# Gating of the convolution branch, Strassen order of the last mix group, and scheduling of its transposes and part loads

A Trainium2 kernel in Tile, reviewed for correctness before it was run.

## The reference

~~~python
import jax, jax.numpy as jnp
from jax import lax
import numpy as np
D_MODEL = 2048
BATCH = 1
SEQ = 512
DEPTH = 1
CONV_WIDTH = D_MODEL // 2
CONV_K = 3
HEAD_DIM = 128
ATTN_WIDTH = D_MODEL // 2
N_HEADS = ATTN_WIDTH // HEAD_DIM
D_FF = 4 * D_MODEL
BLOCK_Q = 128
EPS = 1e-6
SPLIT_SIZES = (CONV_WIDTH, CONV_WIDTH, CONV_WIDTH,
               ATTN_WIDTH, ATTN_WIDTH, ATTN_WIDTH,
               N_HEADS, D_MODEL, D_MODEL)
IN_COLS = sum(SPLIT_SIZES)
SPLIT_POINTS = tuple(int(v) for v in np.cumsum(SPLIT_SIZES)[:-1])
kernel_name = "hybrid_conv_fox_gated_block"
def rmsnorm(x, g):
    xf = x.astype(jnp.float32)
    y = xf * lax.rsqrt(jnp.mean(xf * xf, axis=-1, keepdims=True) + EPS)
    return (y * g.astype(jnp.float32)).astype(x.dtype)
def causal_dwconv(u, w):
    s = u.shape[1]
    up = jnp.pad(u, ((0, 0), (CONV_K - 1, 0), (0, 0)))
    y = w[0] * up[:, 0:s, :]
    for j in range(1, CONV_K):
        y = y + w[j] * up[:, j:j + s, :]
    return y
def forgetting_attention(q, k, v, log_f):
    b, s, h, d = q.shape
    nb = s // BLOCK_Q
    c = jnp.cumsum(log_f, axis=1).transpose(0, 2, 1)
    qh = q.transpose(0, 2, 1, 3)
    kh = k.transpose(0, 2, 1, 3)
    vh = v.transpose(0, 2, 1, 3)
    scale = float(d) ** -0.5
    q_blocks = qh.reshape(b, h, nb, BLOCK_Q, d).transpose(2, 0, 1, 3, 4)
    c_blocks = c.reshape(b, h, nb, BLOCK_Q).transpose(2, 0, 1, 3)
    k_pos = jnp.arange(s)
    def one_block(args):
        qb, cb, i = args
        logits = jnp.einsum('bhqd,bhkd->bhqk', qb, kh).astype(jnp.float32) * scale
        logits = logits + cb[..., :, None] - c[..., None, :]
        q_pos = i * BLOCK_Q + jnp.arange(BLOCK_Q)
        causal = k_pos[None, :] <= q_pos[:, None]
        logits = jnp.where(causal, logits, -jnp.inf)
        p = jax.nn.softmax(logits, axis=-1)
        return jnp.einsum('bhqk,bhkd->bhqd', p.astype(vh.dtype), vh)
    out = lax.map(one_block, (q_blocks, c_blocks, jnp.arange(nb)))
    return out.transpose(1, 0, 3, 2, 4).reshape(b, s, h * d)
def setup_inputs(seed: int = 0) -> dict:
    key = jax.random.key(seed)
    ks = jax.random.split(key, 14)
    nrm = jax.random.normal
    x = nrm(ks[0], (BATCH, SEQ, D_MODEL), jnp.float32)
    g_mix = 1.0 + 0.02 * nrm(ks[1], (DEPTH, D_MODEL), jnp.float32)
    w_in = nrm(ks[2], (DEPTH, D_MODEL, IN_COLS), jnp.float32) * D_MODEL ** -0.5
    b_f = 2.0 + 0.5 * nrm(ks[3], (DEPTH, N_HEADS), jnp.float32)
    b_gate = 0.02 * nrm(ks[4], (DEPTH, 2 * D_MODEL), jnp.float32)
    conv_w = nrm(ks[5], (DEPTH, CONV_K, CONV_WIDTH), jnp.float32) * CONV_K ** -0.5
    w_conv_out = nrm(ks[6], (DEPTH, CONV_WIDTH, D_MODEL), jnp.float32) * CONV_WIDTH ** -0.5
    w_attn_out = nrm(ks[7], (DEPTH, ATTN_WIDTH, D_MODEL), jnp.float32) * ATTN_WIDTH ** -0.5
    w_mix_out = nrm(ks[8], (DEPTH, D_MODEL, D_MODEL), jnp.float32) * D_MODEL ** -0.5
    g_mlp = 1.0 + 0.02 * nrm(ks[9], (DEPTH, D_MODEL), jnp.float32)
    w_ff1 = nrm(ks[10], (DEPTH, D_MODEL, D_FF), jnp.float32) * D_MODEL ** -0.5
    w_ff2 = nrm(ks[11], (DEPTH, D_FF, D_MODEL), jnp.float32) * D_FF ** -0.5
    g_final = 1.0 + 0.02 * nrm(ks[12], (D_MODEL,), jnp.float32)
    return {"x": x, "g_mix": g_mix, "w_in": w_in, "b_f": b_f, "b_gate": b_gate,
            "conv_w": conv_w, "w_conv_out": w_conv_out, "w_attn_out": w_attn_out,
            "w_mix_out": w_mix_out, "g_mlp": g_mlp, "w_ff1": w_ff1, "w_ff2": w_ff2,
            "g_final": g_final}
def reference(x, g_mix, w_in, b_f, b_gate, conv_w, w_conv_out, w_attn_out,
              w_mix_out, g_mlp, w_ff1, w_ff2, g_final):
    b, s, _ = x.shape
    for l in range(DEPTH):
        h = rmsnorm(x, g_mix[l])
        z = jnp.einsum('bsd,dc->bsc', h, w_in[l])
        cb, cc, cv, q, k, v, f_logit, gate_c, gate_a = jnp.split(z, SPLIT_POINTS, axis=-1)
        conv_y = cb * causal_dwconv(cc * cv, conv_w[l])
        conv_branch = jnp.einsum('bsc,cd->bsd', conv_y, w_conv_out[l])
        log_f = jax.nn.log_sigmoid(f_logit.astype(jnp.float32) + b_f[l].astype(jnp.float32))
        attn = forgetting_attention(q.reshape(b, s, N_HEADS, HEAD_DIM),
                                    k.reshape(b, s, N_HEADS, HEAD_DIM),
                                    v.reshape(b, s, N_HEADS, HEAD_DIM), log_f)
        attn_branch = jnp.einsum('bsc,cd->bsd', attn, w_attn_out[l])
        gc = jax.nn.sigmoid(gate_c + b_gate[l, :D_MODEL])
        ga = jax.nn.sigmoid(gate_a + b_gate[l, D_MODEL:])
        merged = gc * conv_branch + ga * attn_branch
        x = x + jnp.einsum('bsd,de->bse', merged, w_mix_out[l])
        h = rmsnorm(x, g_mlp[l])
        u = jnp.square(jax.nn.relu(jnp.einsum('bsd,df->bsf', h, w_ff1[l])))
        x = x + jnp.einsum('bsf,fd->bsd', u, w_ff2[l])
    return rmsnorm(x, g_final)
_drawn_inputs = setup_inputs
def setup_inputs(seed=0):
    import zlib
    import numpy as np
    out = dict(_drawn_inputs(seed))
    spreads = {}
    factors = {'g_mix': 2.867, 'b_gate': 8.0, 'g_mlp': 11.716, 'g_final': 8.474}
    for name, (base, spread) in spreads.items():
        noise = np.random.default_rng([zlib.crc32(name.encode()), seed]).standard_normal(out[name].shape)
        drawn = base * np.exp(spread * noise) if base else spread * noise
        out[name] = __import__('jax').numpy.asarray(drawn.astype(out[name].dtype))
    for name, factor in factors.items():
        out[name] = (out[name] * factor).astype(out[name].dtype)
    return out
~~~

## The kernel before

This version passed the check below.

Parts that the change does not touch are left out, as marked.

~~~python
from contextlib import ExitStack
import concourse.bass as bass
import concourse.tile as tile
from concourse import mybir
from concourse._compat import with_exitstack
from concourse.masks import make_identity
F32 = mybir.dt.float32
F32R = mybir.dt.float32r
BF16 = mybir.dt.bfloat16
AF = mybir.ActivationFunctionType
ALU = mybir.AluOpType
AX = mybir.AxisListType
P = 128
S = 512
D = 2048
KT = D // P
NT = S // P
HS = S // 2
CW = D // 2
CT = CW // P
AW = D // 2
NH = AW // P
DFF = 4 * D
EPS = 1e-6
NEG = -1.0e30
COL_K, COL_Q = 3 * CW + AW, 3 * CW
COL_AV = 3 * CW + 2 * AW
COL_F = COL_AV + AW
COL_GC = COL_F + NH
COL_GA = COL_GC + D
VW = AW // 4
V1W = (AW // 2 + NH) // 2
QSCALE = float(P) ** -0.5
WBUF, SHIFT, PAD = 33 * 64, 16, 16
ORDER = ("A11", "A12", "S4", "S2", "S3", "S1", "A22")
PLACE = {"A11": 0, "A12": 1, "S4": 2, "S2": 3, "S1": 4, "S3": 5, "A22": 6}
@with_exitstack
def tile_hybrid_block(ctx: ExitStack, tc, x, g_mix, w_in, b_f, b_gate, conv_w, w_conv_out,
# ... lines 39 to 43 left out
    const = ctx.enter_context(tc.tile_pool(name="const", bufs=1))
    stat = ctx.enter_context(tc.tile_pool(name="stat", bufs=2))
    main = ctx.enter_context(tc.tile_pool(name="main", bufs=1))
    pp = ExitStack()
    psum = pp.enter_context(tc.tile_pool(name="psum", bufs=1, space=bass.MemoryType.PSUM, reuse_waits="tile"))
    dram = ctx.enter_context(tc.tile_pool(name="dram", bufs=1, space=bass.MemoryType.DRAM))
    def phase(name):
        return tc.tile_pool(name=name, bufs=1, reuse_waits="tile")
    def bank(i, name):
        return psum.tile([P, S], F32, tag=f"p{i}", name=name)
    def pair(i, dt, name):
        return main.tile([P, 2, D], dt, tag=f"t{i}", name=name)
    def otile(shape, name, dt=F32):
        return main.tile(shape, dt, tag="o", name=name, bufs=5)
    v_d = dram.tile([NT, P, AW], F32, name="v_d")
    kq_d = dram.tile([2, NH, P, S], F32, name="kq_d")
    z_d = dram.tile([3, CT, P, S], F32, name="z_d")
    g_d = dram.tile([2, KT, P, S], F32, name="g_d")
    ys_d = dram.tile([P, 2, CT // 2, 7, HS], F32, name="ys_d")
    held_d = dram.tile([4, 4, P, S], F32, name="held_d")
    f_d = dram.tile([P, 7, KT // 2 - 2, HS], F32, name="f_d")
    hu_d = dram.tile([5, P, 2, HS], F32, name="hu_d")
    a_d = dram.tile([CT, P, S], F32, name="a_d")
    x1_d = dram.tile([NT, P, D], F32, name="x1_d")
    s_d = [dram.tile([P, 2, 4, 7, HS], F32, name=f"s_d{i}") for i in range(DFF // 1024)]
    warm = const.tile([P, 1], F32, name="warm")
    nc.vector.memset(warm, 0.0)
    nc.scalar.activation(out=warm, in_=warm, func=AF.Square)
    ident = const.tile([P, P], F32, name="ident")
    make_identity(nc, ident)
    mhalf = const.tile([P, 1], F32, name="mhalf")
    nc.gpsimd.memset(mhalf, -0.5)
    NV = 4 * KT + 3 * CT
    cols = const.tile([P, NV], F32, name="cols")
    bf = const.tile([P, NH], F32, name="bf")
    fl = const.tile([P, NT, NH], F32, name="fl")
    gmixT, gmlpT = cols[:, 0:KT], cols[:, KT:2 * KT]
    bgT = cols[:, 2 * KT:4 * KT]
    cwT = cols[:, 4 * KT:]
    def split(src, hi, lo, one=1.0):
        nc.scalar.activation(out=hi, in_=src, func=AF.Copy, scale=one)
        nc.vector.tensor_tensor(out=lo, in0=src, in1=hi.bitcast(F32), op=ALU.subtract)
# ... lines 86 to 89 left out
    def parts(shape, at=0):
        q, w = shape[1:]
        return tuple(main.tile([P, WBUF], F32R, tag=tag, name=tag, bufs=2)[:, at:at + q * w]
                     .rearrange("p (q c) -> p q c", q=q) for tag in ("th", "tl"))
    otile([P, 2, V1W], "lay")
    for i in range(4):
        main.tile([P, KT // 2, V1W], F32, tag=f"x{i}", name="lay")
    main.tile([P, PAD], F32, tag="pad", name="lay")
# ... lines 98 to 100 left out
    for i in range(8):
        bank(i, "lay")
    def mm_cols(ps, Sx, hi, lo, first, extra=None):
        ps = ps[0].rearrange("p (j s) -> p j s", j=2)
        nq = hi.shape[1]
        for part in range(2):
            for q in range(nq):
                Sh, Sl = Sx(q)
                if extra == "first" and part == 0 and q == 0:
                    nc.tensor.matmul(ps[:, 0, :192], hi[:, q, :P], Sh[:, :192], start=True, stop=False,
                                     skip_group_check=True)
                elif extra and extra != "first" and part == 0:
                    extra(q, Sh, hi[:, q, :])
                for j in range(2):
                    o, js = ps[:, j, :], slice(j * P, (j + 1) * P)
                    if part == 0:
                        nc.tensor.matmul(o, hi[:, q, js], Sh, start=first and q == 0 and j == 0, stop=False,
                                         skip_group_check=True)
                        nc.tensor.matmul(o, hi[:, q, js], Sl, start=False, stop=False, skip_group_check=True)
                    else:
                        nc.tensor.matmul(o, lo[:, q, js], Sh, start=False, stop=q == nq - 1, skip_group_check=True)
    def mm_rows(ps, Sx, hi, lo, first, extra=None, blocks=range(2)):
        nq, w = hi.shape[1], hi.shape[2]
        for b in blocks:
            o = ps[b][:, :w] if len(ps) == 2 else ps[0][:, b * w:(b + 1) * w]
            begin = first and (b == 0 or len(ps) == 2)
            ts = slice(b * P, (b + 1) * P)
            for part in range(2):
                for q in range(nq):
                    Sh, Sl = (e[:, ts] for e in Sx(q))
                    if extra == "first" and part == 0 and q == 0 and b == 0:
                        nc.tensor.matmul(o[:, :192], Sh, hi[:, q, :192], start=True, stop=False, skip_group_check=True)
                    if part == 0:
                        nc.tensor.matmul(o, Sh, hi[:, q, :], start=begin and q == 0, stop=False, skip_group_check=True)
                        nc.tensor.matmul(o, Sl, hi[:, q, :], start=False, stop=False, skip_group_check=True)
                    else:
                        nc.tensor.matmul(o, Sh, lo[:, q, :], start=False, stop=q == nq - 1, skip_group_check=True)
    def moving(t):
        return lambda q: (t[:, 0, q, :], t[:, 1, q, :])
    free, later = [0, 1, 2, 3], []
    class Group:
        def __init__(self, view, c1, c2, w, ST, mm, banks, put, scale=1.0, extra={}, after={}):
            self.extra, self.after = extra, after
            self.view, self.cs, self.w, self.ST, self.mm, self.banks = view, (c1, c2), w, ST, mm, banks
            self.put, self.scale, self.at = put, scale, {}
            self.nq = view.shape[0] // (2 * P)
        def load(self, i, j):
            t = main.tile([P, self.nq, self.w], F32, tag=f"x{free[0]}", name=f"x{i}{j}")
            self.at[i, j] = free.pop(0)
            c = self.cs[j]
            src = self.view[:, c:c + self.w].rearrange("(q two p) c -> two p q c", two=2, p=P)
            nc.sync.dma_start(out=t, in_=src[i])
            return t
        def acc(self, which):
            return [bank(i, which) for i in self.banks["abcd".index(which)]]
        def run(self, ps, n, src, first):
            hi, lo = parts([P, self.nq, self.w], SHIFT if self.w == HS else 0)
            split(src, hi, lo)
            if n in self.extra:
                self.mm(ps, self.ST(n), hi, lo, first, self.extra[n])
            else:
                self.mm(ps, self.ST(n), hi, lo, first)
            self.after.get(n, lambda: None)()
        def snap(self, ps, scale=1.0):
            s = otile([P, 2, self.w], "o")
            if len(ps) == 1:
                nc.scalar.activation(out=s, in_=ps[0][:, :2 * self.w].rearrange("p (b c) -> p b c", b=2), func=AF.Copy,
                                     scale=scale)
            else:
                for b in range(2):
                    nc.scalar.activation(out=s[:, b, :], in_=ps[b][:, :self.w], func=AF.Copy, scale=scale)
            return s
        def plus(self, s, ps, scale=1.0):
            if len(ps) == 1:
                pairs = [(s, ps[0][:, :2 * self.w].rearrange("p (b c) -> p b c", b=2))]
            else:
                pairs = [(s[:, b, :], ps[b][:, :self.w]) for b in range(2)]
            for o, p in pairs:
                if scale == 1.0:
                    add(o, p, o)
                else:
                    nc.vector.scalar_tensor_tensor(out=o, in0=p, scalar=scale, in1=o, op0=ALU.mult, op1=ALU.add)
        def done(self, *ij):
            free.append(self.at.pop(ij))
        def head(self, keep=False, between=lambda: None, order=((0, 0), (1, 0)), rows=lambda i: None):
            X = self.X = {}
            for i, ij in enumerate(order):
                X[ij] = self.load(*ij)
                rows(i)
            self.a = self.acc("a")
            self.run(self.a, "A11", X[0, 0], True)
            s1 = self.snap(self.a)
            between()
            b = self.acc("b")
            self.run(b, "A12", X[1, 0], True)
            self.plus(s1, b)
            if not keep:
                self.done(0, 0)
                self.done(1, 0)
            self.put(0, 0, s1)
        def quarters(self, *order):
            X = self.X if self.at else {}
# ... lines 203 to 206 left out
        def tail(self):
            X = self.quarters((0, 1), (1, 1))
            a = self.a
            c = self.acc("c")
            self.run(c, "S4", X[1, 1], True)
            sub(X[0, 0], X[0, 1], X[0, 0])
            sub(X[0, 1], X[1, 1], X[0, 1])
            sub(X[1, 1], X[1, 1], X[0, 0])
            self.run(a, "S2", X[1, 1], False)
            sub(X[1, 0], X[1, 0], X[1, 1])
            self.done(1, 1)
            s2 = self.snap(a)
            while later:
                later.pop(0)()
            d = self.acc("d")
            self.run(d, "S3", X[0, 1], True)
            self.done(0, 1)
            d1 = self.snap(d, self.scale)
            self.run(a, "S1", X[0, 0], False)
            self.done(0, 0)
            s4 = self.snap(a, self.scale)
            add(d1, d1, s4)
            self.put(1, 1, d1)
            self.plus(s4, c, self.scale)
            self.put(0, 1, s4)
            self.run(d, "A22", X[1, 0], False)
            self.done(1, 0)
            self.plus(s2, d)
            self.put(1, 0, s2)
        def tail2(self):
            X = self.quarters((0, 1), (0, 0), (1, 1), (1, 0))
            a = self.a
            sub(X[0, 0], X[0, 1], X[0, 0])
            c = self.acc("c")
            self.run(c, "S1", X[0, 0], True)
            sub(X[0, 1], X[1, 1], X[0, 1])
            d = self.acc("d")
            self.run(d, "S3", X[0, 1], True)
            sub(X[0, 1], X[1, 1], X[0, 0])
            self.done(0, 0)
            d1 = self.snap(d, self.scale)
            self.plus(d1, c, self.scale)
            self.run(a, "S2", X[0, 1], False)
            sub(X[1, 0], X[1, 0], X[0, 1])
            self.done(0, 1)
            s2 = self.snap(a)
            while later:
                later.pop(0)()
            self.plus(d1, a, self.scale)
            self.put(1, 1, d1)
            self.run(c, "S4", X[1, 1], False)
            self.done(1, 1)
            s4 = self.snap(c, self.scale)
            self.plus(s4, a, self.scale)
            self.put(0, 1, s4)
            self.run(d, "A22", X[1, 0], False)
            self.done(1, 0)
            self.plus(s2, d)
            self.put(1, 0, s2)
    def eights(t, w=S):
        return tuple(t[:, e].rearrange("p (k s) -> p k s", s=w) for e in range(2))
    def wchunk(view, k0, c0, slot):
        raw = main.tile([P, 4, S], F32, tag=f"x{slot}", name="raw")
        nc.sync.dma_start(out=raw, in_=view[k0 * P:(k0 + 4) * P, c0:c0 + S].rearrange("(q p) c -> p q c", p=P))
        hi, lo = parts([P, 4, S])
        split(raw, hi, lo)
        return hi, lo
    turns, cycle = [0], [0, 3, 2]
    def slot():
        turns[0] += 1
        return cycle[turns[0] % 3]
    def gemm_t(view, kt, c0, act, banks, consume, order=range(4), between={}):
        ps = [bank(i, "pt") for i in banks]
        for k0 in range(0, kt, 4):
            hi, lo = wchunk(view, k0, c0, slot())
            for j in order:
                js = slice(j * P, (j + 1) * P)
                for q in range(4):
# ... lines 285 to 287 left out
                    nc.tensor.matmul(ps[j], hi[:, q, js], xl, start=False, stop=False)
                    nc.tensor.matmul(ps[j], lo[:, q, js], xh, start=False, stop=k == kt - 1)
                if k0 + 4 == kt:
                    consume(j, ps[j])
            between.get(k0 // 4, lambda: None)()
    def mm3(ps, xh, xl, hi, lo, first, last):
        nc.tensor.matmul(ps, xh, hi, start=first, stop=False)
        nc.tensor.matmul(ps, xh, lo, start=False, stop=False)
        nc.tensor.matmul(ps, xl, hi, start=False, stop=last)
    def gemm_n(view, kt, c0, act, banks, consume, toks=range(NT), between={}):
        ps = {t: bank(i, "pn") for t, i in zip(toks, banks)}
        for k0 in range(0, kt, 4):
            hi, lo = wchunk(view, k0, c0, slot())
            for t in toks:
                for q in range(4):
# ... lines 303 to 307 left out
    def rstd_of(part, both=False):
        v = stat.tile([P, 1], F32, tag="v", name="v")
        nc.vector.tensor_reduce(out=v, in_=part, axis=AX.X, op=ALU.add)
        r = stat.tile([P, 1], F32, tag="r", name="r")
# ... lines 312 to 315 left out
    class Quarters:
        def __init__(self, ph, gT):
# ... lines 318 to 322 left out
            self.h2 = self.quad(ph.tile([P, 2, D], F32, tag="h", name="h2"))
# ... lines 324 to 328 left out
        def tiles(self, n):
            self.ST[n] = self.quad(pair(PLACE[n], F32R, n))
        def put(self, n, src, ts=slice(0, HS), one=1.0):
            split(src[:, :, ts], self.ST[n][:, 0, :, ts], self.ST[n][:, 1, :, ts], one)
        def turn(self, ts, cs, dgs, banks):
            n = S // (P * len(ts))
            out = []
# ... lines 336 to 359 left out
        def sums(self):
            H = self.H
# ... lines 362 to 378 left out
    rows = main.tile([NV, P], F32, tag="x3", name="rows")
# ... lines 380 to 388 left out
    ss1 = const.tile([P, NT, 5], F32, name="ss1")
# ... lines 390 to 393 left out
    dgs = {t: main.tile([P, WBUF], F32, tag="th", name="dg", bufs=2)[:, :P] for t in (1, 0)}
# ... lines 395 to 399 left out
    def factors_of(ts):
        n = len(ts)
        v, r = (stat.tile([P, 2], F32, tag=f"{k}2", name=k) for k in "vr")
# ... lines 403 to 432 left out
    gV0 = Group(w_in, COL_AV, COL_AV + VW, VW, Q1.moving, mm_rows, ((4,), (3,), (6,), (7,)), store_v(0, VW))
    def kq(hp, banks):
        return Group(w_in, COL_K + hp * HS, COL_Q + hp * HS, HS, Q1.moving, mm_cols, banks, store_kq(hp), QSCALE,
                     extra={"S3": "first"})
# ... lines 437 to 459 left out
    def at(name, shape=None, dt=F32):
        return pb.tile(shape or [P, S], dt, tag="at", name=name, bufs=6)
    fa = const.tile([P, NT, NH], F32, name="fa")
# ... lines 463 to 465 left out
    lf = const.tile([P, NT, NH], F32, name="lf")
# ... lines 467 to 480 left out
    cn = const.tile([P, NT, NH], F32, name="cn")
    nc.vector.tensor_scalar(out=cn.rearrange("p t h -> p (t h)"), in0=pcn[:, :NT * NH], scalar1=-1.0, scalar2=None,
                            op0=ALU.mult)
    identb = const.tile([P, P], BF16, name="identb")
    nc.vector.tensor_copy(identb, ident)
    maskb = const.tile([P, P], BF16, name="maskb")
# ... lines 487 to 489 left out
    cparts = pb.tile([96, S], BF16, name="cparts")
# ... lines 491 to 500 left out
    sel = pb.tile([96, NH, P], BF16, name="sel")
# ... lines 502 to 510 left out
    def attend(h):
# ... lines 512 to 517 left out
        for qi in range(NT):
# ... lines 519 to 524 left out
            nm = stat.tile([P, 1], F32, tag="nm", name="nm")
            nc.vector.tensor_reduce(out=nm, in_=sc[:, :n], axis=AX.X, op=ALU.max, negate=True)
            bias = stat.tile([P, 1], F32, tag="bias", name="bias")
# ... lines 528 to 530 left out
            sm = stat.tile([P, 1], F32, tag="sm", name="sm")
            nc.scalar.activation(out=p[:, :n], in_=sc[:, :n], func=AF.Exp, bias=bias, accum_out=sm)
            rs = stat.tile([P, 1], F32, tag="rs", name="rs")
# ... lines 534 to 545 left out
    begin = {(q, k): const.tile([P, 1], F32, name=f"begin{q}{k}") for q in range(CT // 2) for k in range(3)}
    for b in begin.values():
        nc.vector.memset(b, 1.0)
    seen = const.tile([P, 1], F32, name="seen")
# ... lines 550 to 554 left out
    def conv_load(q):
        tiles = []
        for e in range(2):
            t = {n: pq.tile([P, S], F32, tag=f"{n}{e}", name=n) for n in ("cb", "cc", "cv")}
            for k, n in enumerate(("cb", "cc", "cv")):
                nc.gpsimd.dma_start(out=t[n], in_=z_d[k, 2 * q + e])
            t["u"] = pq.tile([P, S + 2], F32, tag=f"u{e}", name="u")
# ... lines 562 to 574 left out
    def conv_sums(q, tiles):
# ... lines 576 to 582 left out
        for t, h, n, w in ((even, tiles[0]["u"], 0, HS), (odd, tiles[1]["u"], 1, S), (s13, tiles[1]["cc"], 3, S),
                           (s24, tiles[1]["cb"], 5, S)):
            split(t[:, :w], h[:, :w].bitcast(F32R), t[:, :w])
            for e, o in enumerate((h, t)):
                nc.gpsimd.dma_start(out=ys_d[:, e, q, n:n + w // HS], in_=o[:, :w].rearrange("p (n s) -> p n s", s=HS))
    def apart(i, name="S4", row=4):
        spare = bank(i, "spare")
        def extra(q, Sh, h):
            if q == row:
                nc.tensor.matmul(spare[:, :192], h[:, :P], Sh[:, :192], start=True, stop=True)
# ... lines 593 to 623 left out
    for f in range(0, KT, 2):
# ... lines 625 to 630 left out
        if n == 4 + CT:
# ... lines 632 to 634 left out
            araw = [pr.tile([P, 4, S], F32, tag=f"araw{i}", name="araw") for i in range(2)]
# ... lines 636 to 642 left out
    YS = {}
# ... lines 644 to 648 left out
    for place, names, first in ((0, ("A11", "A12"), 0), (1, ("S1", "S3"), 3), (5, ("S2", "S4"), 5)):
        load_y(main.tile([P, 2, CT // 2, 2, HS], F32R, tag=f"t{place}", name="ys"), names, first)
# ... lines 651 to 659 left out
    load_y(pc_.tile([P, 2, CT // 2, 1, HS], F32R, tag="y22", name="ys"), ("A22",), 2)
    cycle[:], turns[0] = [i for i in free if i != 1], 2
    class Columns(Group):
        def load(self, i, j):
            if (1 - i, j) not in self.at:
                self.at[i, j] = main.tile([P, 2, self.nq, self.w], F32, tag=f"x{slot()}", name=f"y{j}")
            else:
                self.at[i, j] = self.at[1 - i, j]
            t, c = self.at[i, j][:, i], self.cs[j]
            src = self.view[:, c:c + self.w].rearrange("(q two p) c -> two p q c", two=2, p=P)
            nc.sync.dma_start(out=t, in_=src[i])
            return t
        def done(self, *ij):
            self.at.pop(ij)
    class Products:
        def __init__(self):
            self.at = {}
        def tile(self, t, units):
            for e, u in enumerate(units):
                self.at[u] = t[:, e]
        def place(self, k, units):
            self.tile(main.tile([P, 4, 2, 2, HS], F32R, tag=f"t{k}", name="M"), units)
        def moving(self, n):
            return lambda q: tuple(self.at[n, q // 2][:, e, q % 2, :] for e in range(2))
        def quads(self, c, t):
            (a11, a12), (a21, a22) = ([h[:, par] for par in range(2)] for h in t)
# ... lines 686 to 688 left out
            def one():
                s1.append(otile([P, 2, HS], "s1"))
                add(s1[0], a21, a22)
                put("S1", s1[0])
            def three():
                sub(a21, a11, a21)
                put("S3", a21)
            def two():
                sub(a11, s1[0], a11)
                put("S2", a11)
            def four():
                sub(a12, a12, a11)
                put("S4", a12)
            return {"A11": lambda: put("A11", a11), "A12": lambda: put("A12", a12), "S1": one, "S3": three, "S2": two,
                    "S4": four, "A22": lambda: put("A22", a22)}
    M = Products()
    merged, quads3 = {}, {}
    def conv_out(c, banks):
        def put(i, j, v):
            ts = slice(i * HS, (i + 1) * HS)
            nc.gpsimd.dma_start(out=held_d[c, 2 * j:2 * j + 2, :, ts].rearrange("k p s -> p k s"), in_=v)
        whole(Columns(w_conv_out, c * S, c * S + HS, HS, YS.get, mm_cols, tuple((b,) for b in banks), put,
                      extra={"A11": "first", "S3": "first"}))
    whole_of = {}
    def onto(c, j, g, op):
        if c in whole_of:
            o = whole_of[c][:, :, j % 2, j // 2, :]
            nc.vector.tensor_tensor(out=o, in0=o, in1=g.rearrange("p (h s) -> p h s", h=2), op=op)
        else:
            for h in range(2):
                o = merged[c][h][:, j % 2, j // 2, :]
                nc.vector.tensor_tensor(out=o, in0=o, in1=g[:, h * HS:(h + 1) * HS], op=op)
    def bring(c):
        if c < 3:
            t = main.tile([P, 2, 2, 2, HS], F32, tag="x1", name="merged")
            merged[c] = t[:, 0], t[:, 1]
            whole_of[c] = t
        else:
            merged[c] = [pm.tile([P, 2, 2, HS], F32, tag=f"f{i}", name="merged") for i in range(2)]
        for h in range(2):
            for par in range(2):
                nc.gpsimd.dma_start(out=merged[c][h][:, par], in_=held_d[c, par::2, :, h * HS:(h + 1) * HS].rearrange(
                    "j p s -> p j s"))
        for j in range(4):
            hg = otile([P, S], "hg")
            nc.gpsimd.dma_start(out=hg, in_=g_d[0, 4 * c + j])
            onto(c, j, hg, ALU.mult)
    def attn_out(c, banks, last=False, **how):
        def cons_at(j, ps):
            g = otile([P, S], "gt")
            nc.sync.dma_start(out=g, in_=g_d[1, 4 * c + j])
            nc.vector.tensor_tensor(out=g, in0=ps, in1=g, op=ALU.mult)
            onto(c, j, g, ALU.add)
            if last and j == 2:
                M.place(2, [(n, 3) for n in ("A11", "A12", "S1", "S3")])
                M.place(3, [(n, 3) for n in ("S2", "S4", "A22")])
                quads3.update(M.quads(3, merged[3]))
                quads3["A11"]()
            if last and j == 3:
                quads3["A12"]()
        gemm_t(w_attn_out, CT, c * S, aact, banks, cons_at, **how)
    def all_of(c):
        for step in M.quads(c, merged[c]).values():
            step()
        bring(c + 1)
    lower, upper = range(4), range(4, 8)
    M.place(4, [(n, 0) for n in ("A11", "A12", "S1", "S3")])
    M.place(6, [("S2", 0), ("S4", 0), ("A22", 0), ("A22", 1)])
    conv_out(0, lower)
    attn_out(0, upper, between={0: lambda: bring(0)})
    conv_out(1, lower)
    attn_out(1, upper, between={0: lambda: all_of(0)})
    conv_out(2, lower)
    conv_out(3, upper)
    M.place(0, [("A11", 1), ("A12", 1), ("A11", 2), ("A12", 2)])
    M.place(1, [("S1", 1), ("S3", 1), ("S1", 2), ("S3", 2)])
    M.place(5, [("S2", 1), ("S4", 1), ("S2", 2), ("S4", 2)])
    ph.close()
    ph = ExitStack()
    pm = ph.enter_context(phase("pm"))
    M.tile(pm.tile([P, 1, 2, 2, HS], F32R, tag="m22", name="M"), [("A22", 2)])
    attn_out(2, lower, between={0: lambda: all_of(1)})
    attn_out(3, upper, between={0: lambda: all_of(2)}, order=(0, 2, 1, 3), last=True)
    n = turns[0] + 1
    free[:] = [cycle[(n + i) % 3] for i in range(3)] + [1]
    ss2 = const.tile([P, NT, 9], F32, name="ss2")
# ... lines 775 to 778 left out
    PARTS = ("A11", "A12", "A22", "S1", "S3", "S2", "S4")
    def begin_part(n, k):
        Q2[n] = pair(k, F32R, n).rearrange("p e (q s) -> p e q s", q=KT // 2)
        nc.gpsimd.dma_start(out=Q2[n][:, 1, :KT // 2 - 2].bitcast(F32), in_=f_d[:, PARTS.index(n)])
    def split_part(n):
        lo = Q2[n][:, 1, :KT // 2 - 2]
        split(lo.bitcast(F32), Q2[n][:, 0, :KT // 2 - 2], lo)
    class Mix:
        def __init__(self, g):
            self.g, self.last = g, g == 3
            self.F = [pm.tile([P, 2, 2, HS], F32, tag=f"f{i}", name="f") for i in range(2)]
            self.x, self.missing = {}, []
            self.rows(0, 0, pm.tile([P, 2, HS], F32, tag="xr", name="xr"))
# ... lines 792 to 795 left out
        def put(self, i, j, v):
            g = self.g
            c = g * S + j * HS
            add(v, v, self.x.pop((i, j)))
            for t in range(2):
                square_part(v[:, t, :], ss2[:, 2 * i + t, 2 * g + j:2 * g + j + 1], bank(4, "junk")[:, :HS])
            nc.gpsimd.dma_start(out=x1_d[2 * i:2 * i + 2, :, c:c + HS].rearrange("t p c -> p t c"), in_=v)
            waiting.append(lambda: self.turn(i, j, v))
            if (i, j) == (0, 0):
                self.rows(1, 1, otile([P, 2, HS], "xr"))
                self.rows(0, 1, pm.tile([P, 2, HS], F32, tag="xr", name="xr"))
        def turn(self, i, j, v):
            g = self.g
            k = 4 * g + 2 * j
            pt = bank(5 + (2 * i + j) % 3, "ptr").rearrange("p (two s) -> p two s", two=2)
            for par in range(2):
                for t in range(2):
                    nc.tensor.transpose(pt[:, par, t * P:(t + 1) * P], v[:, t, par * P:(par + 1) * P], ident)
            gs = [gmlpT[:, k + par:k + par + 1] for par in range(2)]
            if self.last and i == 0:
                for par, n in enumerate(("A11", "A12")):
                    if n not in Q2:
                        self.missing.append((n, par, j))
                        continue
                    hi, lo = (Q2[n][:, e, 2 * g + j, :] for e in range(2))
                    nc.scalar.activation(out=hi, in_=pt[:, par, :], func=AF.Copy, scale=gs[par])
                    nc.vector.scalar_tensor_tensor(out=lo, in0=pt[:, par, :], scalar=gs[par], in1=hi.bitcast(F32),
                                                   op0=ALU.mult, op1=ALU.subtract)
            for par in range(2):
                nc.scalar.activation(out=self.F[i][:, par, j, :], in_=pt[:, par, :], func=AF.Copy, scale=gs[par])
            if (i, j) == (0, 1) and not self.last:
                for par, n in enumerate(("A11", "A12")):
                    self.out(n, self.F[0][:, par])
        def supply(self):
            for n, par, j in self.missing:
                split(self.F[0][:, par, j], *(Q2[n][:, e, 2 * self.g + j, :] for e in range(2)))
        def fourth(self):
            self.rows(1, 0, otile([P, 2, HS], "xr"))
        def out(self, n, src):
            g = self.g
            if self.last:
                split(src, Q2[n][:, 0, 2 * g:], Q2[n][:, 1, 2 * g:])
            else:
                nc.gpsimd.dma_start(out=f_d[:, PARTS.index(n), 2 * g:2 * g + 2], in_=src)
        def sums(self):
            (a11, a12), (a21, a22) = ([f[:, par] for par in range(2)] for f in self.F)
            s1 = pm.tile([P, 2, HS], F32, tag="s1", name="s1")
# ... lines 843 to 845 left out
            sub(a12, a12, a11)
            self.parts = {"S1": s1, "S3": a21, "S2": a11, "S4": a12, "A22": a22}
            if not self.last:
                for n, src in self.parts.items():
                    self.out(n, src)
    waiting = []
    def turn_waiting():
        while waiting:
            waiting.pop(0)()
    class Steps(dict):
        def add(self, n, *fs):
            self.setdefault(n, []).extend(fs)
        def get(self, n, default):
            return lambda: [f() for f in dict.get(self, n, [])]
    before = None
    for g in range(4):
        mix = Mix(g)
        after = Steps()
        if g == 0:
            for n, n2 in zip(("A12", "S1", "S3", "S2", "S4"), ("S1", "S3", "S2", "S4", "A22")):
                after.add(n, quads3[n2])
        for n in ("A11", "S1", "S4", "A22"):
            after.add(n, turn_waiting)
        if before:
            after.add("A11", before.sums)
        after.add("S2", mix.fourth)
        if g == 3:
            after.add("A12", lambda: begin_part("A11", 0))
            after.add("S1", lambda: split_part("A11"))
            after.add("S3", lambda: begin_part("A12", 4))
            after.add("S2", lambda: split_part("A12"), mix.supply)
            after.add("S4", lambda: begin_part("S1", 1))
        group = Group(w_mix_out, g * S, g * S + HS, HS, M.moving, mm_rows, steady(g), mix.put, after=after,
                      extra={"A12": "first"})
        group.head(True)
        group.tail2()
        before = mix
    def factors(common, r):
        ms = const.tile([P, NT], F32, name="ms")
        nc.vector.tensor_reduce(out=ms, in_=ss2, axis=AX.X, op=ALU.add)
        nc.gpsimd.tensor_tensor(out=r, in0=ms, in1=mhalf.to_broadcast([P, NT]), op=ALU.pow)
        ones = const.tile([P, P], F32, name="ones")
        nc.vector.memset(ones, 1.0 / S)
        pt = bank(6, "mean")
        nc.tensor.matmul(pt[:, :NT], ones, ms, start=True, stop=True)
        mean, back = (const.tile([P, 1], F32, name=n) for n in ("mean", "back"))
        nc.vector.tensor_reduce(out=mean, in_=pt[:, :NT], axis=AX.X, op=ALU.add)
        nc.gpsimd.tensor_tensor(out=common, in0=mean, in1=mhalf, op=ALU.pow)
        nc.vector.reciprocal(out=back, in_=common)
        nc.vector.tensor_scalar(out=r, in0=r, scalar1=back, scalar2=None, op0=ALU.mult)
        nc.vector.tensor_tensor(out=r, in0=r, in1=r, op=ALU.mult)
    held, first_held, AHEAD = [], [], 5
    def put_u(g):
        quarters = {}
        def square(v, out):
            nc.scalar.activation(out=out, in_=v, func=AF.Square)
        def sums(j):
            r = pf.tile([P, 7, HS], F32, tag="r", name="r")
            if j == 0:
                nc.scalar.activation(out=r[:, 0:2], in_=held.pop(0), func=AF.Copy)
            else:
                square(quarters[0, j], r[:, 0:2])
            low = quarters[1, j]
            square(low[:, 1, :], r[:, 5, :])
            square(low[:, 0, :], low[:, 0, :])
# ... lines 911 to 914 left out
            h = pf.tile([P, 7, HS], F32R, tag="rh", name="rh")
# ... lines 916 to 920 left out
        def hold():
            c = pf.tile([P, 2, HS], F32, tag="c", name="c")
            square(quarters[0, 0], c)
            held.append(c)
        def fetch(g):
            c = pf.tile([P, 2, HS], F32, tag="c", name="c")
# ... lines 927 to 944 left out
        return put
    def ff1(g, banks):
        return Group(w_ff1, g * S, g * S + HS, HS, second_moving, mm_cols, banks, put_u(g),
                     extra={"S3": "first"} if g < AHEAD else apart(0, "S2", 0))
    common, turned = const.tile([P, 1], F32, name="common"), const.tile([P, NT], F32, name="turned")
# ... lines 950 to 953 left out
    heads = [ff1(g, ((a,), (3,), (1,), (7,))) for g, a in enumerate((5, 0, 2, 4, 5))]
    heads[0].after = Steps(A11=[turn_waiting, mix.sums], A12=[lambda: factors(common, turned)])
    heads[0].head(False, lambda: begin_part("S3", 2))
    behind_heads("S1")
# ... lines 958 to 975 left out
    US = ((4, ("A11", "A12")), (1, ("S2", "S3")), (3, ("S1", "A22")), (2, ("S4",)))
    def load_sums(seg, ks, ST):
        for k in ks:
            place, names = US[k]
            t = main.tile([P, 2, 4, len(names), HS], F32R, tag=f"t{place}", name="us")
# ... lines 981 to 997 left out
    pairs = ph.enter_context(tc.tile_pool(name="pairs", bufs=1, space=bass.MemoryType.PSUM, reuse_waits="tile"))
    xp = [pair(i, F32, "x1") for i in (5, 6)]
    x1 = [xp[t // 2][:, t % 2] for t in range(NT)]
    ss3 = const.tile([P, NT, 5], F32, name="ss3")
    nc.vector.memset(ss3[:, :, 4:5], EPS)
    NSEG, NW = DFF // 1024, 1024
# ... lines 1004 to 1018 left out
    class Final:
        def __init__(self, t):
            self.t, self.x = t, x1[t]
            self.v, self.r = rstd_of(ss3[:, t, :], both=True)
# ... lines 1023 to 1035 left out
    def residual(i, j, cg):
        c = 2 * cg + j
        old = pg.tile([P, 2, S], F32, tag="old", name="old", bufs=2)
# ... lines 1039 to 1044 left out
    def banks2(i, name):
        return tuple(pairs.tile([P, S], F32, tag=f"q{i}{e}", name=name) for e in range(2))
    def unit(seg, cg, ST):
# ... lines 1048 to 1053 left out
        for i, j in ((0, 1), (1, 1), (0, 0), (1, 0)) if end else ((0, 0), (1, 0), (0, 1), (1, 1)):
            at[i, j] = free.pop(0)
            t = main.tile([P, 4, S], F32, tag=f"x{at[i, j]}", name=f"y{i}{j}")
# ... lines 1057 to 1059 left out
            X[i, j] = t
        def run(ps, n, src, first):
            hi, lo = parts([P, 4, S])
            split(src, hi, lo)
# ... lines 1064 to 1078 left out
        t2 = main.tile([P, 4, S], F32, tag="t0", name="t2")
        if end:
            one = const.tile([P, 1], F32, name="one")
# ... lines 1082 to 1100 left out
            p4 = (main.tile([P, 4, S], F32R, tag="t0", name="th4"),
                  main.tile([P, 4, S], F32R, tag=f"x{at[0, 1]}", name="tl4"))
# ... lines 1103 to 1142 left out
    for seg in range(NSEG):
        ST = us0
        if seg > 0:
            ST = {}
            load_sums(seg, range(4), ST)
        if seg == 1:
            gf = pg.tile([P, D], F32, tag="h", name="gf")
# ... lines 1150 to 1153 left out
_INS = ['x', 'g_mix', 'w_in', 'b_f', 'b_gate', 'conv_w', 'w_conv_out', 'w_attn_out', 'w_mix_out', 'g_mlp',
        'w_ff1', 'w_ff2', 'g_final']
_OUTS = [((1, 512, 2048), 'float32')]
def kernel(**inputs):
# ... lines 1158 to 1164 left out
    for name in _INS:
        a = _np.ascontiguousarray(inputs[name])
        arrays[f"in_{name}_dram"] = a
        args.append(nc.dram_tensor(f"in_{name}_dram", a.shape, _mybir.dt.from_np(a.dtype), kind="ExternalInput").ap())
    for i, (shape, dtype) in enumerate(_OUTS):
        dt = _mybir.dt.from_np(_np.dtype(dtype))
        args.append(nc.dram_tensor(f"out_{i}_dram", shape, dt, kind="ExternalOutput").ap())
# ... lines 1172 to 1177 left out
~~~

## The change

The gate product of the convolution branch moves from `bring` into `conv_out`, which prefetches four gate tiles per column group and multiplies each quadrant as it leaves the Strassen product. For group 0 the gated result goes straight into the merged tile and skips the trip through `held_d`. The last mix group gets its own tail, `tail3`, which finishes C12 early. Its transposes and the loads of the `A12` and `S1` parts are rescheduled to match. A dummy matmul is replaced by a per-group offset of the weight parts, and deferred work in `tail2` runs earlier.

~~~diff
--- before.py
+++ after.py
@@ -138,10 +138,10 @@
     def moving(t):
         return lambda q: (t[:, 0, q, :], t[:, 1, q, :])
     free, later = [0, 1, 2, 3], []
     class Group:
-        def __init__(self, view, c1, c2, w, ST, mm, banks, put, scale=1.0, extra={}, after={}):
-            self.extra, self.after = extra, after
+        def __init__(self, view, c1, c2, w, ST, mm, banks, put, scale=1.0, extra={}, after={}, shift=SHIFT):
+            self.extra, self.after, self.shift = extra, after, shift
             self.view, self.cs, self.w, self.ST, self.mm, self.banks = view, (c1, c2), w, ST, mm, banks
             self.put, self.scale, self.at = put, scale, {}
             self.nq = view.shape[0] // (2 * P)
         def load(self, i, j):
@@ -153,9 +153,9 @@
             return t
         def acc(self, which):
             return [bank(i, which) for i in self.banks["abcd".index(which)]]
         def run(self, ps, n, src, first):
-            hi, lo = parts([P, self.nq, self.w], SHIFT if self.w == HS else 0)
+            hi, lo = parts([P, self.nq, self.w], self.shift if self.w == HS else 0)
             split(src, hi, lo)
             if n in self.extra:
                 self.mm(ps, self.ST(n), hi, lo, first, self.extra[n])
             else:
@@ -245,21 +245,49 @@
             sub(X[0, 1], X[1, 1], X[0, 0])
             self.done(0, 0)
             d1 = self.snap(d, self.scale)
             self.plus(d1, c, self.scale)
+            while later:
+                later.pop(0)()
             self.run(a, "S2", X[0, 1], False)
             sub(X[1, 0], X[1, 0], X[0, 1])
             self.done(0, 1)
             s2 = self.snap(a)
-            while later:
-                later.pop(0)()
             self.plus(d1, a, self.scale)
             self.put(1, 1, d1)
             self.run(c, "S4", X[1, 1], False)
             self.done(1, 1)
             s4 = self.snap(c, self.scale)
             self.plus(s4, a, self.scale)
             self.put(0, 1, s4)
+            self.run(d, "A22", X[1, 0], False)
+            self.done(1, 0)
+            self.plus(s2, d)
+            self.put(1, 0, s2)
+        def tail3(self):
+            X = self.quarters((0, 1), (0, 0), (1, 1), (1, 0))
+            a = self.a
+            sub(X[0, 0], X[0, 1], X[0, 0])
+            c = self.acc("c")
+            self.run(c, "S1", X[0, 0], True)
+            sub(X[0, 0], X[1, 1], X[0, 0])
+            d1 = self.snap(c)
+            self.run(a, "S2", X[0, 0], False)
+            sub(X[1, 0], X[1, 0], X[0, 0])
+            self.done(0, 0)
+            s2 = self.snap(a)
+            self.plus(d1, a)
+            self.run(c, "S4", X[1, 1], False)
+            sub(X[0, 1], X[1, 1], X[0, 1])
+            self.done(1, 1)
+            s4 = self.snap(c)
+            self.plus(s4, a)
+            self.put(0, 1, s4)
+            d = self.acc("d")
+            self.run(d, "S3", X[0, 1], True)
+            self.done(0, 1)
+            self.plus(d1, d)
+            self.put(1, 1, d1)
             self.run(d, "A22", X[1, 0], False)
             self.done(1, 0)
             self.plus(s2, d)
             self.put(1, 0, s2)
@@ -703,11 +731,21 @@
                     "S4": four, "A22": lambda: put("A22", a22)}
     M = Products()
     merged, quads3 = {}, {}
     def conv_out(c, banks):
+        gates = {}
+        for i, j in ((0, 0), (1, 1), (0, 1), (1, 0)):
+            gates[i, j] = pc_.tile([P, 2, HS], F32, tag="hg", name="gates", bufs=4)
+            k = 4 * c + 2 * j
+            nc.gpsimd.dma_start(out=gates[i, j], in_=g_d[0, k:k + 2, :, i * HS:(i + 1) * HS].rearrange("k p s -> p k s"))
+        if c == 0:
+            place_merged(c)
         def put(i, j, v):
             ts = slice(i * HS, (i + 1) * HS)
-            nc.gpsimd.dma_start(out=held_d[c, 2 * j:2 * j + 2, :, ts].rearrange("k p s -> p k s"), in_=v)
+            o = whole_of[c][:, i, :, j, :] if c == 0 else v
+            nc.vector.tensor_tensor(out=o, in0=v, in1=gates[i, j], op=ALU.mult)
+            if c > 0:
+                nc.gpsimd.dma_start(out=held_d[c, 2 * j:2 * j + 2, :, ts].rearrange("k p s -> p k s"), in_=o)
         whole(Columns(w_conv_out, c * S, c * S + HS, HS, YS.get, mm_cols, tuple((b,) for b in banks), put,
                       extra={"A11": "first", "S3": "first"}))
     whole_of = {}
     def onto(c, j, g, op):
@@ -717,23 +755,20 @@
         else:
             for h in range(2):
                 o = merged[c][h][:, j % 2, j // 2, :]
                 nc.vector.tensor_tensor(out=o, in0=o, in1=g[:, h * HS:(h + 1) * HS], op=op)
-    def bring(c):
+    def place_merged(c):
         if c < 3:
-            t = main.tile([P, 2, 2, 2, HS], F32, tag="x1", name="merged")
+            t = whole_of[c] = main.tile([P, 2, 2, 2, HS], F32, tag="x1", name="merged")
             merged[c] = t[:, 0], t[:, 1]
-            whole_of[c] = t
         else:
             merged[c] = [pm.tile([P, 2, 2, HS], F32, tag=f"f{i}", name="merged") for i in range(2)]
+    def bring(c):
+        place_merged(c)
         for h in range(2):
             for par in range(2):
                 nc.gpsimd.dma_start(out=merged[c][h][:, par], in_=held_d[c, par::2, :, h * HS:(h + 1) * HS].rearrange(
                     "j p s -> p j s"))
-        for j in range(4):
-            hg = otile([P, S], "hg")
-            nc.gpsimd.dma_start(out=hg, in_=g_d[0, 4 * c + j])
-            onto(c, j, hg, ALU.mult)
     def attn_out(c, banks, last=False, **how):
         def cons_at(j, ps):
             g = otile([P, S], "gt")
             nc.sync.dma_start(out=g, in_=g_d[1, 4 * c + j])
@@ -754,9 +789,9 @@
     lower, upper = range(4), range(4, 8)
     M.place(4, [(n, 0) for n in ("A11", "A12", "S1", "S3")])
     M.place(6, [("S2", 0), ("S4", 0), ("A22", 0), ("A22", 1)])
     conv_out(0, lower)
-    attn_out(0, upper, between={0: lambda: bring(0)})
+    attn_out(0, upper)
     conv_out(1, lower)
     attn_out(1, upper, between={0: lambda: all_of(0)})
     conv_out(2, lower)
     conv_out(3, upper)
@@ -806,9 +841,9 @@
                 self.rows(0, 1, pm.tile([P, 2, HS], F32, tag="xr", name="xr"))
         def turn(self, i, j, v):
             g = self.g
             k = 4 * g + 2 * j
-            pt = bank(5 + (2 * i + j) % 3, "ptr").rearrange("p (two s) -> p two s", two=2)
+            pt = bank((5, 6, 7, 6 if self.last else 5)[2 * i + j], "ptr").rearrange("p (two s) -> p two s", two=2)
             for par in range(2):
                 for t in range(2):
                     nc.tensor.transpose(pt[:, par, t * P:(t + 1) * P], v[:, t, par * P:(par + 1) * P], ident)
             gs = [gmlpT[:, k + par:k + par + 1] for par in range(2)]
@@ -863,23 +898,24 @@
         after = Steps()
         if g == 0:
             for n, n2 in zip(("A12", "S1", "S3", "S2", "S4"), ("S1", "S3", "S2", "S4", "A22")):
                 after.add(n, quads3[n2])
-        for n in ("A11", "S1", "S4", "A22"):
+        for n in ("A11", "S1", "A22") if g < 3 else ("A11", "S1", "S3"):
             after.add(n, turn_waiting)
         if before:
             after.add("A11", before.sums)
-        after.add("S2", mix.fourth)
-        if g == 3:
+        if g < 3:
+            after.add("S2", mix.fourth)
+        else:
             after.add("A12", lambda: begin_part("A11", 0))
             after.add("S1", lambda: split_part("A11"))
-            after.add("S3", lambda: begin_part("A12", 4))
-            after.add("S2", lambda: split_part("A12"), mix.supply)
-            after.add("S4", lambda: begin_part("S1", 1))
+            after.add("S4", mix.fourth)
+            after.add("S3", lambda: begin_part("A12", 4), lambda: split_part("A12"), mix.supply)
+            after.add("A22", lambda: begin_part("S1", 1))
         group = Group(w_mix_out, g * S, g * S + HS, HS, M.moving, mm_rows, steady(g), mix.put, after=after,
-                      extra={"A12": "first"})
+                      shift=16 * g)
         group.head(True)
-        group.tail2()
+        (group.tail2 if g < 3 else group.tail3)()
         before = mix
     def factors(common, r):
         ms = const.tile([P, NT], F32, name="ms")
         nc.vector.tensor_reduce(out=ms, in_=ss2, axis=AX.X, op=ALU.add)
~~~

## The check

The check is the build for the chip, then a run in the instruction-level simulator with its race detector on. The run must end, and the outputs must be finite and agree with the reference within bounds. The ways it can end:

A. it passes
B. a data race: two accesses to the same memory (SBUF, PSUM or DRAM) that nothing orders, a PSUM bank conflict among them
C. a semaphore race: a wait that different increments can meet, or an increment or clear that is not ordered with a wait and can change what the wait sees
D. deadlock or hang: instructions wait on each other for ever, whether the build finds the cycle, the simulator stops, or the run times out
E. NaN or inf turns up in an output or on the way
F. wrong values: finite, but they differ from the reference by more than the check allows
G. a read of memory that was never written or still holds another tile's data, or an access out of bounds
H. the build refuses the kernel: no space, an operand or instruction that the hardware rules do not allow, or a check of the builder such as low-precision accumulation
I. the chip stops the program with an error

## The review, before the run

**Algebra of `tail3`.** With T1 = B12−B11, the code forms c = P5 and T2 = B22−T1 in `X[0, 0]`. Then a = P1+P6 = U2 and `X[1, 0]` = B21−T2 = −T4.
- `d1` = P5+U2.
- c gains P3, so `s4` = P5+P3+U2 = C12.
- d = P7, so `d1` = U2+P5+P7 = C22.
- d gains −P4, so `s2` = U2+P7−P4 = C21.

`X[0, 1]` is still B12 when T3 is formed, and `X[1, 1]` is never overwritten. The `first` flags are True for c on S1 and for d on S3, and False on the later accumulations. The scale is 1 in this group, so omitting `self.scale` is harmless.

**Transposes in the last group.** `turn_waiting` runs after A11, S1 and S3.
- (0,0) turns after S1 and (0,1) after S3.
- (1,1) and (1,0) turn after A11 of `heads[0]`, whose accumulator already holds bank 5. Leaving (1,1) on bank 5 would block there, but `6 if self.last else 5` avoids it.
- Bank 6 is free again before `bank(6, "mean")`, and bank 7 is free before `heads[0]` takes it for d.
- `mix.sums` follows `turn_waiting` in the same list, so all of F is written first.

For g<3, (1,1) and (0,1) both turn after A22, on banks 5 and 6. F[0] for (0,0) is already filled when (0,1) sends A11 and A12 out.

**Q2 parts.** `begin_part("A11", 0)` follows A12, the last reader of t0. `begin_part("A12", 4)` follows S3, which is the last reader of t4 in the new order S1, S2, S4, S3, A22. `begin_part("S1", 1)` comes after S3 has left t1. A12 is not in Q2 at either turn, so `missing` holds j=0 and j=1. `supply` runs after `turn_waiting` and `begin_part`, so it fills both before `heads[0]` reads them.

**Slots of tag "o", five buffers.** The peak in g=3 is xr11, d1, s2, xr10 and s4, which is exactly five. s4 takes the slot of s1, whose transposes and store were issued earlier. In g<3 the peak is four. No cycle appears.

**Merged tile.** `whole_of[c][:, i, :, j, :]` is [P, parity, HS], and block 2j+b maps to parity b and half j. This agrees with `onto` and with the load in `bring`. Slot x1 is outside `cycle`, so no weight load takes it during `conv_out(0)`. All four quadrants are written before `attn_out(0, upper)` adds to them. Groups 1 to 3 store gated values and `bring` no longer multiplies, so each group is gated exactly once. The gate slice `k:k+2` with k=4c+2j has the same layout as `held_d`.

**Gate buffers.** Four tiles serve four puts, in the order in which the puts occur. The next group's loads wait only for multiplies traced earlier. `ph.close()` comes after the last use.

**Space.** The gates add 4×2 KiB to `pc_`, which visibly holds `y22` at 8 KiB, making 16 KiB. Phase `pm` holds f0, f1, xr, s1 and m22, also 16 KiB, and fitted before. A further hidden tile in `pc_` would break this.

**Shift.** 48+2048 = 2096, within `WBUF` = 2112. The dropped "first" matmul was overwritten by the real start matmul, so no value depends on it.

**`later` in `tail2`.** It now runs with one fewer "o" tile live and the same three accumulators. It also runs before `done(0, 1)`, so one fewer x slot is free. Its contents are not visible. `tail3` does not drain it, but `Mix.put` adds nothing to it.

**Least trusted.** The SBUF budget of `pc_` and the hidden contents of `later` deserve the least trust, followed by the hidden `steady(g)` banks.

Chances: A 80%, B 3%, C 1%, D 6%, E 1%, F 3%, G 2%, H 4%, I 0%.

Forecast: A.

## The result

The version passed the check. It also gave the right result on a Trainium2 chip.

## An earlier try

An earlier version of this change deadlocked:

~~~text
DeadlockException: Deadlock detected!
Tile ptr_12987 (needed by I-12988, InstMatmult from kernel.py::848) is waiting for a slot of tag 'p5' of pool 'psum' (bufs=1); all of that tag's slots are held by a_12934.
Tile x10_13648 (needed by I-13649, InstDMACopy from kernel.py::152) is waiting for a slot of tag 'x3' of pool 'main' (bufs=1); all of that tag's slots are held by x01_13345.
Tile x01_13762 (needed by I-13763, InstDMACopy from kernel.py::152) is waiting for a slot of tag 'x2' of pool 'main' (bufs=1); all of that tag's slots are held by x11_13349.
Tile x00_13764 (needed by I-13765, InstDMACopy from kernel.py::152) is waiting for a slot of tag 'x1' of pool 'main' (bufs=1); all of that tag's slots are held by x10_13351.
Tile th_13466 (needed by I-13468, InstActivation from kernel.py::84) is waiting for a slot of tag 'th' (without tag= or offset=, a tile's tag is its name) of pool 'main' (bufs=2); all of that tag's slots are held by th_13355, th_13409.
Tile x11_13766 (needed by I-13767, InstDMACopy from kernel.py::152) is waiting for a slot of tag 'x0' of pool 'main' (bufs=1); all of that tag's slots are held by x00_13646.
[cut]
~~~

From that version to this one:

~~~diff
--- before.py
+++ after.py
@@ -836,19 +836,19 @@
                 square_part(v[:, t, :], ss2[:, 2 * i + t, 2 * g + j:2 * g + j + 1], bank(4, "junk")[:, :HS])
             nc.gpsimd.dma_start(out=x1_d[2 * i:2 * i + 2, :, c:c + HS].rearrange("t p c -> p t c"), in_=v)
             waiting.append(lambda: self.turn(i, j, v))
             if (i, j) == (0, 0):
                 self.rows(1, 1, otile([P, 2, HS], "xr"))
                 self.rows(0, 1, pm.tile([P, 2, HS], F32, tag="xr", name="xr"))
         def turn(self, i, j, v):
             g = self.g
             k = 4 * g + 2 * j
-            pt = bank(5 + (2 * i + j) % 3, "ptr").rearrange("p (two s) -> p two s", two=2)
+            pt = bank((5, 6, 7, 6 if self.last else 5)[2 * i + j], "ptr").rearrange("p (two s) -> p two s", two=2)
             for par in range(2):
                 for t in range(2):
                     nc.tensor.transpose(pt[:, par, t * P:(t + 1) * P], v[:, t, par * P:(par + 1) * P], ident)
             gs = [gmlpT[:, k + par:k + par + 1] for par in range(2)]
             if self.last and i == 0:
                 for par, n in enumerate(("A11", "A12")):
                     if n not in Q2:
                         self.missing.append((n, par, j))
                         continue
~~~

## Why

**The transpose bank of (1, 1) decides.** The earlier try and this version differ by one line, so the runs settle this place. The earlier line was `pt = bank(5 + (2 * i + j) % 3, "ptr")`, which gives (1, 1) bank 5.

In the last group, `turn_waiting` follows A11, S1 and S3. `put(1, 1)` and `put(1, 0)` come later in `tail3`, so both are turned in the list after A11 of `heads[0]`, with (1, 1) first.

`heads[0]` has 5 as its bank "a". In code order the holder comes first: the A11 matmuls write `a`, and only then does the `after` list write `ptr`. The message shows this pair: `ptr_12987` waits for `p5`, held by `a_12934`.

The numbers agree if tiles and instructions share one counter, as `ptr_12987` and `I-12988` suggest. After `a_12934` come two tiles of `parts`, two instructions of `split` and 48 matmuls (8 `q` × 2 halves × 3). That ends at 12986, and the next number is 12987.

The holder cannot let go first. Every tail shown accumulates S2 onto `a` with `first` False. The last S2 part comes from `mix.sums`, which reads `F[1]` (its S2 line is left out; `quads` forms S2 as a21 + a22 − a11), and the j = 1 half of `F[1]` is copied out of that same `ptr`. So `ptr` waits for `a`, and `a` waits for work that needs `ptr`. The later waits over the `x` and `th` slots have higher numbers and fit as consequences, but the cut message does not prove this.

With `(5, 6, 7, 6 if self.last else 5)`, (1, 1) uses bank 6. The (0, 1) transpose used that bank after S3, and `bank(6, "mean")` is first written later, after A12. Bank 7 serves (1, 0) before `heads[0]` writes its "d".

**Order of sums in `tail3`.** `d1 = self.snap(c)` reads c before `self.run(c, "S4", X[1, 1], False)` adds to it. With the snap after that run, C22 would carry an extra product (not run). `X[0, 1]` is still the raw quarter when `sub(X[0, 1], X[1, 1], X[0, 1])` forms the S3 operand.

**The A12 part.** The list after S3 is `turn_waiting`, `begin_part("A12", 4)`, `split_part("A12")`, `mix.supply`. Both (0, 0) and (0, 1) were turned while A12 was absent from `Q2`, so `missing` has both halves when `supply` runs. With `supply` ahead of the (0, 1) turn, index 7 would not be filled by it (not run). S3 is also the last reader of group 0's products in `t4`.

**The gate.** Each quadrant is multiplied once, by `gates[i, j]` in `conv_out`. Had the loop in `bring` stayed, groups 1 to 3 would be gated twice (not run). The merged tile of group 0 now takes `x1` earlier. The line `cycle[:], turns[0] = [i for i in free if i != 1], 2` keeps the weight loads off that slot.

**The dropped dummy matmul.** A12 still begins with a real matmul with `start=True`, so no value came from the dummy. The largest shift is 48, and 48 + 2048 = 2096 fits `WBUF` = 2112.

**Not settled.** The banks from `steady(g)`, the contents of `later`, the order inside `behind_heads` and the full size of `pc_` are not visible. For these only the result speaks. No run isolates the gate move, the new shift or the earlier draining of `later`.

## On a chip

The Trainium skill's page "PSUM — Partial Sum Buffer" says that a start flag which clears the written-bits of another group still open gives wrong sums and no error, and that the bits left by earlier work persist. The simulator follows these bits within its own run; what an earlier kernel left in them on a chip is not part of the check as described. Here the result reports the right output on a Trainium2 chip, which answers this for that run; nothing shown covers other inputs or other prior states.

## The review in hindsight

The forecast was right, and the deciding step was this: "Leaving (1,1) on bank 5 would block there, but `6 if self.last else 5` avoids it." The review placed the (1, 1) turn after A11 of `heads[0]`, saw that its accumulator already held bank 5, and read the new bank table as the answer. The earlier try shows exactly that wait.

One step was left short. "Would block" was stated without showing why `a` keeps the bank. The missing link is that `a` must still take S2, whose last part comes from `mix.sums`, which needs the blocked transpose. That link separates a deadlock from a delay. The checks of bank 6 against "mean" and of bank 7 against "d" were made and agree with the pass. The places named as least trusted were ones whose code was left out, and the pass closes them only as far as this run.

## What to carry to other kernels

When a change moves deferred work to another point in the schedule, list the PSUM banks already written and not yet released at the new point, and compare them with each bank the deferred work asks for. For each clash, ask whether the holder's release needs a result of the waiter: if it does, the build finds a deadlock, as the earlier try did. A bank formula that was safe at the old point has to be worked out again for every index that can now run at the new one.
